# A change to a kernel

A Trainium2 kernel in raw Bass. Each change is traced through the code before it is run; then its result is given, and at the end why.

## The inputs

From the reference program:

~~~python
D_MODEL = 1024
BATCH = 1
SEQ = 256
DEPTH = 1
CHUNK = 64
RET_HEADS = 4
RET_DK = 128
RET_DV = 256
RET_QK_WIDTH = RET_HEADS * RET_DK
RET_V_WIDTH = RET_HEADS * RET_DV
LRU_WIDTH = 1024
LRU_BLOCKS = 4
LRU_BLOCK = LRU_WIDTH // LRU_BLOCKS
LRU_CONV = 4
LRU_C = 8.0
LRU_MIN_RAD = 0.9
LRU_MAX_RAD = 0.999
D_FF = 3 * D_MODEL
FFN_CONV = 3
ROPE_BASE = 10000.0
RMS_EPS = 1e-6
GN_EPS = 1e-6
IN_SIZES = (RET_QK_WIDTH, RET_QK_WIDTH, RET_V_WIDTH, RET_V_WIDTH,
            LRU_WIDTH, LRU_WIDTH, D_MODEL, D_MODEL)
D_IN = sum(IN_SIZES)
SPLIT_POINTS = tuple(sum(IN_SIZES[:i + 1]) for i in range(len(IN_SIZES) - 1))
DEPTH_2 = 2
D_MIX = D_MODEL
GLA_HEADS = 4
GLA_DV = 64
GLA_DK = GLA_DV // 2
GLA_GATE_RANK = 16
GLA_TAU = 16.0
GLA_CHUNK = 64
CONV_CH = D_MIX // 4
CONV_WIDTH = 31
SWA_Q_HEADS = 8
SWA_KV_HEADS = 2
SWA_HEAD_DIM = 64
SWA_WINDOW = 128
SWA_BLOCK = 128
D_FF_2 = 2816
LN_EPS = 1e-5
_drawn_inputs = setup_inputs
def setup_inputs(seed=0):
    out = dict(first_inputs(seed))
    for name, value in second_inputs(seed + 1).items():
        if name != "x":
            out[name + "_2"] = value
    return out
def setup_inputs(seed=0):
    import zlib
    import numpy as np
    out = dict(_drawn_inputs(seed))
    spreads = {}
    factors = {'merge_gate_b': 8.0,
     'ret_gn_w': 4.042,
     'lru_b_r': 52.164,
     'lru_b_i': 29.375,
     'ffn_conv_b': 2.881,
     'conv_ln_b_2': 3.617,
     'lru_conv_b': 3.187,
     'norm2_w': 2.786}
    for name, (base, spread) in spreads.items():
        noise = np.random.default_rng([zlib.crc32(name.encode()), seed]).standard_normal(out[name].shape)
        drawn = base * np.exp(spread * noise) if base else spread * noise
        out[name] = __import__('jax').numpy.asarray(drawn.astype(out[name].dtype))
    for name, factor in factors.items():
        out[name] = (out[name] * factor).astype(out[name].dtype)
    return out
~~~

## The kernel

This version passes the check below. Parts that the changes do not touch are left out, as marked.

~~~python
from contextlib import ExitStack
import numpy as np
import concourse.bass as bass
from concourse import mybir
F32 = mybir.dt.float32
F32R = mybir.dt.float32r
I32 = mybir.dt.int32
U8 = mybir.dt.uint8
ACT = mybir.ActivationFunctionType
ALU = mybir.AluOpType
AX = mybir.AxisListType.X
P = 128
T = 256
TT = T // P
D = 1024
KT = D // P
UC = 256
FT = UC // P
NS = 3
HEADS, DK, DV, CH = 4, 128, 256, 64
DFF1, DFF2 = 3072, 2816
NF1, NF2 = DFF1 // P, DFF2 // P
DIN2 = 2064
LAYERS = 2
SWH, SWD = 8, 64
GH, GDK, GDV = 4, 32, 64
TAPS = 31
LEV = 8
RMS_EPS = 1e-6
LN_EPS = 1e-5
SQ2PI = 0.7978845608028654
GELU_C = 0.044715
MAGIC = 12582912.0
# ... lines 34 to 42 left out
UL_DOWN_A = NF2
UL_MIX = NF2 + 12
UL_WOUT = UL_MIX + 9
UL_UP_B = UL_WOUT + 4
UL_DOWN_B = UL_UP_B + NF2
UL = UL_DOWN_B + 12
# ... lines 49 to 56 left out
GL_DOWN_A = NF2
GL_MIX = NF2 + 4
GL_WOUT = GL_MIX + 9
GL_UP_B = GL_WOUT + 4
GL_DOWN_B = GL_UP_B + NF2
GL = GL_DOWN_B + 4
TOTAL_UNITS = U1_END + LAYERS * UL
QUERY_UNITS = [U1_END + UL * l + UL_MIX + 5 + n for l in range(LAYERS) for n in range(2)]
PSM_SC, PSM_O, PSM_MEAN, PSM_VAR, PSM_1 = range(5)
(PSM_SWA, PSM_GLA, PSM_CROSS, PSM_L) = (0, 2, 10, 11)
PS7_N0, PS7_SINK, PS7_N1, PS7_NF, PS7_1 = range(5)
# ... lines 68 to 70 left out
BANK_MIX, BANK_WOUT, BANK_UP_B = NF2 % 3, (NF2 + 9) % 3, (NF2 + 13) % 3
VCOL = 128
V1 = {"norm1": 0, "gate_b": 8, "gn": 24, "lconv_w": 32, "lconv_b": 64, "b_r": 72, "b_i": 80, "lam": 88,
      "norm2": 96, "norm_f": 104}
V1B = {"fconv_w": 0, "fconv_b": 72}
VL = {"norm": 0, "conv_w": 48, "conv_b": 110, "ln_g": 112, "ln_b": 114, "gla_g": 116}
# ... lines 77 to 89 left out
        after = (a[:, None] > mid[None, :]) & (a[:, None] <= a[None, :])
        before = (a[:, None] > a[None, :]) & (a[:, None] <= mid[None, :])
# ... lines 92 to 111 left out
COLS, TABLE, MASKS = tables()
NKEEP = COLS["alibi"][1]
NFIRST = COLS["lev"][0]
def after(eng, s, n, e=0):
    if not isinstance(e, int):
        eng.wait_ge(s, e + n)
    elif n + e > 0:
        eng.wait_ge(s, n + e)
def build(nc, io, out):
    with ExitStack() as ctx:
        def sb(name, shape, dt=F32, scope=ctx):
            return scope.enter_context(nc.sbuf_tensor(name, shape, dt))
        def sem(name):
            return ctx.enter_context(nc.semaphore(name))
        x = sb("x", [P, KT, T])
        hn = sb("hn", [P, KT, T])
        sq = sb("sq", [P, KT, T])
# ... lines 129 to 134 left out
        def const(name):
            return keep[:, COLS[name][0]:COLS[name][1]]
        ident, means, headsel = const("ident"), const("means"), const("headsel")
        masks = sb("masks", [P, LEV, P], U8)
        vecs = sb("vecs", [P, 4, VCOL])
        var2, rstd2 = sb("var2", [P, 2]), sb("rstd2", [P, 2])
        var8, rstd8 = sb("var8", [P, 8]), sb("rstd8", [P, 8])
# ... lines 142 to 157 left out
        m1.close()
        x_in, x_scrap, x_out = (tile[:, :, :].rearrange("p (t a) n -> p t (a n)", t=TT) for tile in (hn, e3, sq))
        qk_raw, qk_sw, qk_rot = e_xl[:, :, 0:T], e2, e3
        xl, xc, la = e_xl, e2, e_xl[:, :, 3:T + 3]
        o_ret, g_ret, y_lru, i_gate = e5, e6, e7, e3
        h_lru, a_sq, ga, gb, gel, a_lru = e5, e6, e4, hn, hn, sq
        v_ret = e4[:, :, :].rearrange("p (t a) n -> p t (a n)", t=TT)
        st_ret = sq[:, :, :].rearrange("p a b -> p (a b)")
        masks_f32 = e7[:, 0:4, :].rearrange("p k n -> p (k n)")
        pos_i, ang_t, ang = e4[:, 0, :].bitcast(I32), e5, e6
# ... lines 168 to 184 left out
        gr, og, th2, sq2 = (sb(n, [P, 2, T], scope=m2) for n in ("gr", "og", "th2", "sq2"))
        m2.close()
        cg, cub = gu[:, :, 0, :], gu[:, :, 1, :]
        qe = sq[:, :, :].rearrange("p (t a) (b i) -> p t (a b) i", t=TT, b=2)
        lg, qs, ca, ks = (pt[:, a:a + 2 * n, :].rearrange("p (n b) i -> p n (b i)", b=2)
                          for a, n in ((0, 5), (10, 4), (18, 2), (22, 1)))
        ks = ks[:, 0, :]
        stream = [ctx.enter_context(nc.psum_tensor(f"stream{n}", [P, 512], F32)) for n in range(3)]
        psm = ctx.enter_context(nc.psum_tensor("psm", [P, 4, 512], F32))
        ps7 = ctx.enter_context(nc.psum_tensor("ps7", [P, 512], F32))
        raw_loaded = [sem(f"raw_loaded{s}") for s in range(NS)]
        w_hi_ready, w_split, unit_used = sem("w_hi_ready"), sem("w_split"), sem("unit_used")
        rg_done, group_evac = sem("rg_done"), sem("group_evac")
        psm_full, psm_free, ps7_full, ps7_free, stat_full = (sem(n) for n in (
            "psm_full", "psm_free", "ps7_full", "ps7_free", "stat_full"))
        x_loaded, ident_loaded, small_loaded, late_loaded, x_turned, x_stat, vecs_turned, out_turned, out_ready, out_stored = (
            sem(n) for n in ("x_loaded", "ident_loaded", "small_loaded", "late_loaded", "x_turned", "x_stat", "vecs_turned",
                             "out_turned", "out_ready", "out_stored"))
        pool_init, dve_chain, act_chain = sem("pool_init"), sem("dve_chain"), sem("act_chain")
        sq_sum, hb_ready = sem("sq_sum"), sem("hb_ready")
        x_ready, sq_ready, var_ready, rstd_ready, normed, a_hi_ready, a_split = (sem(n) for n in (
            "x_ready", "sq_ready", "var_ready", "rstd_ready", "normed", "a_hi_ready", "a_split"))
        mean_ready, var8_ready, rstd8_ready = sem("mean_ready"), sem("var8_ready"), sem("rstd8_ready")
        op_ready, op_hi_ready, op_split = sem("op_ready"), sem("op_hi_ready"), sem("op_split")
        th_ready, h_hi_ready, h_split, tap_ready, conv_done, csq_ready, cube_ready = (sem(n) for n in (
            "th_ready", "h_hi_ready", "h_split", "tap_ready", "conv_done", "csq_ready", "cube_ready"))
        ang_ready, trig_ready, swapped, rot_done, act_gate, lam_arg, lam_exp, lru_conv0, lru_act = (sem(n) for n in (
            "ang_ready", "trig_ready", "swapped", "rot_done", "act_gate", "lam_arg", "lam_exp", "lru_conv0", "lru_act"))
        o_sq, ge_sq, ge_cube, ge_th, ge_done, v_ready, sqrt_done = (sem(n) for n in (
            "o_sq", "ge_sq", "ge_cube", "ge_th", "ge_done", "v_ready", "sqrt_done"))
        ez_ready, glog_ready, lev_ready, e_ready, qe_ready, ke_ready, zeroed, gate_ready, sums_ready, pv_full, pt_full, pt_free = (sem(n) for n in (
            "ez_ready", "glog_ready", "lev_ready", "e_ready", "qe_ready", "ke_ready", "zeroed", "gate_ready", "sums_ready", "pv_full",
            "pt_full", "pt_free"))
        conv_full, centred, centred_var, conv_rstd = (sem(n) for n in (
            "conv_full", "centred", "centred_var", "conv_rstd"))
        og_sq, yc_ready, yc_sq, silu_in, silu_th, ss_ready, ss_exp, p_ready = (sem(n) for n in (
            "og_sq", "yc_ready", "yc_sq", "silu_in", "silu_th", "ss_ready", "ss_exp", "p_ready"))
        N_SMALL, N_LATE = 4, 3
        def rows(ap, r0=0, n=KT):
            return ap[r0:r0 + n * P, :].rearrange("(k p) n -> p k n", p=P)
        def pair2(bank):
            return bank.rearrange("p (a b) -> p a b", a=2)
        block = ctx.enter_context(nc.Block())
        @block.sync
        def _(sp):
            def fill(c, e, halves):
                s = c % NS
                if not (isinstance(e, int) and c + NS * e < NS):
                    after(sp, w_split, c - NS + 1, e * NS)
                for dst, src in halves(raw[s]):
                    sp.dma_start(dst, src).then_inc(raw_loaded[s], 16)
            def plain(src, n=KT):
                return lambda r: [(r[:, 0:4, :], src[:, 0:4, :]), (r[:, 4:n, :], src[:, 4:n, :])]
            def pair(first, second):
                return lambda r: [(r[:, :, 0:P], first), (r[:, :, P:UC], second)]
            def interleaved(first, second):
                return lambda r: [(r[:, :, SWD * (2 * j + g):SWD * (2 * j + g) + SWD], src[:, :, SWD * j:SWD * j + SWD])
                                  for j in range(2) for g, src in enumerate((first, second))]
            sp.dma_start(x_in, io["x"][0].rearrange("(t p) d -> p t d", p=P)).then_inc(x_loaded, 16)
            w_in = rows(io["w_in"][0])
            cols = [at + UC * i for at, m in ((0, 2), (512, 2), (1024, 4), (3072, 4), (4096, 4), (2048, 4))
                    for i in range(m)]
# ... lines 247 to 250 left out
            for name in ("lru_w_r", "lru_w_i"):
                fill(c, 0, plain(io[name][0].rearrange("b (k p) n -> p (b k) n", p=P)))
                c += 1
            for i in range(8):
                fill(c, 0, plain(w_in[:, :, 5120 + UC * i:5120 + UC * i + UC]))
                c += 1
            for name in ("w_ret_o", "w_lru_o", "w_out"):
                for i in range(4):
                    fill(c, 0, plain(rows(io[name][0])[:, :, UC * i:UC * i + UC]))
                    c += 1
            w_up = rows(io["ffn_w_up"][0])
            with sp.Fori(0, NF1 // 3) as i:
                for j in range(3):
                    fill(U1_UP + j, i, pair(w_up[:, :, bass.ds(i * (3 * P) + j * P, P)],
                                            w_up[:, :, bass.ds(i * (3 * P) + (j * P + DFF1), P)]))
            with sp.Fori(0, 2) as i:
                for j in range(6):
                    src = rows(io["ffn_w_down"][0], KT * P * (j % 3))
                    fill(U1_DOWN + j, i * 2, plain(src[:, :, bass.ds(i * 512 + UC * (j // 3), UC)]))
            def ffn(c, l, f):
                g_rows, u_rows = rows(io["ffn_w_gate_2"][l, f]), rows(io["ffn_w_up_2"][l, f])
                fill(c, 0, pair(g_rows[:, :, 0:P], u_rows[:, :, 0:P]))
                with sp.Fori(0, (NF2 - 1) // 3) as i:
                    for j in range(3):
                        at = bass.ds(i * (3 * P) + (j + 1) * P, P)
                        fill(c + 1 + j, i, pair(g_rows[:, :, at], u_rows[:, :, at]))
                with sp.Fori(0, 2) as i:
                    for j in range(6):
                        n = min(KT, NF2 - KT * (j % 3))
                        src = rows(io["ffn_w_down_2"][l, f], KT * P * (j % 3), n)
                        fill(c + NF2 + j, i * 2, plain(src[:, :, bass.ds(i * 512 + UC * (j // 3), UC)], n))
            for l in range(LAYERS):
                c0 = U1_END + UL * l
                ffn(c0, l, 0)
                c = c0 + UL_MIX
                wi = rows(io["w_in_2"][l])
                fill(c, 0, lambda r: [(r[:, 0:4, 0:P], wi[:, 0:4, 768:768 + P]), (r[:, 4:8, 0:P], wi[:, 4:8, 768:768 + P])])
                for n, col in enumerate((0, 784, 1040, 1808)):
# ... lines 289 to 297 left out
            for g in range(4):
                cols = slice(UC * g, UC * g + UC)
                sp.wait_ge(out_ready, g + 1)
                sp.dma_start(out[0].rearrange("(t p) d -> p t d", p=P)[:, :, cols], x_out[:, :, cols]).then_inc(out_stored, 16)
            sp.wait_ge(out_stored, 4 * 16)
        @block.gpsimd
        def _(pool):
# ... lines 305 to 309 left out
            def power_norm():
                for k in range(1, 6):
                    pool.wait_ge(sq_ready, KT * done["norm"] + k + 1)
                    if k > 1:
                        pool.wait_ge(sq_sum, 5 * done["norm"] + k - 1)
                    nc.gpsimd.tensor_tensor(sq[:, 0, :], sq[:, 0, :], sq[:, k, :], ALU.add).then_inc(sq_sum, 1)
                done["norm"] += 1
                inverse_root()
            def inverse_root():
                pool.wait_ge(var_ready, done["norm"] + 1)
                nc.gpsimd.tensor_tensor(rstd2[:, :], var2[:, :], mhalf[:, 0:1].broadcast_to([P, 2]),
                                        ALU.pow).then_inc(rstd_ready, 1)
            def power_heads(n):
                done["head"] += 1
                pool.wait_ge(var8_ready, done["head"])
                nc.gpsimd.tensor_tensor(rstd8[:, 0:n], var8[:, 0:n], mhalf[:, 0:1].broadcast_to([P, n]),
                                        ALU.pow).then_inc(rstd8_ready, 1)
# ... lines 327 to 353 left out
        def _(act):
            count = {"chain": 0, "normed": 0}
            def link(ins):
                count["chain"] += 1
                ins.then_inc(act_chain, 1)
                act.wait_ge(act_chain, count["chain"])
            def hi(c, e=0):
                if isinstance(e, int) and c + NS * e >= TOTAL_UNITS:
                    return
                s = c % NS
                queries = sum(q <= c and q % NS == s for q in QUERY_UNITS)
                after(act, raw_loaded[s], 32 * (c // NS + 1 + queries), e * 32)
                if not (isinstance(e, int) and c + NS * e < NS):
                    after(act, unit_used, c - NS + 1, e * NS)
                nc.scalar.activation(w_hi[s][:, :, :], raw[s][:, :, :], ACT.Copy).then_inc(w_hi_ready, 1)
            def squares(src, tiles=range(KT)):
                for k in tiles:
                    nc.scalar.activation(sq[:, k, :], src[:, k, :], ACT.Square).then_inc(sq_ready, 1)
            def x_squares(n):
                for k in range(KT):
                    act.wait_ge(x_ready, KT * n + k + 1)
                    squares(x, (k,))
            def bank_squares(unit, bank, n):
                act.wait_ge(unit_used, unit + 1)
                for f in range(FT):
                    nc.scalar.activation(sq[:, FT * n + f, :], bank[:, f * T:f * T + T], ACT.Square).then_inc(sq_ready, 1)
            def x_hi(n, group, col):
                for k in range(KT):
                    act.wait_ge(x_ready, KT * n + k + 1)
                    nc.scalar.activation(a_hi[:, k, :], x[:, k, :], ACT.Identity,
                                         scale=vecs[:, group, col + k:col + k + 1]).then_inc(a_hi_ready, 1)
                    squares(x, (k,))
            def norm_hi():
                for k in range(KT):
                    count["normed"] += 1
                    act.wait_ge(normed, count["normed"])
                    nc.scalar.activation(a_hi[:, k, :], hn[:, k, :], ACT.Copy).then_inc(a_hi_ready, 1)
            def operand_hi(dst, src, ready, used=0):
                act.wait_ge(*ready)
                after(act, unit_used, used)
                nc.scalar.activation(dst, src, ACT.Copy).then_inc(op_hi_ready, 1)
            def op(n):
                return op_ready, n
            act.dma_start(keep[:, 0:NFIRST], io["table"][:, 0:NFIRST]).then_inc(ident_loaded, 16)
            act.dma_start(sq[:, 0:2, :].rearrange("p a b -> p (a b)"), io["vec_rows"]).then_inc(small_loaded, 16)
            act.dma_start(pos_i, io["positions"].broadcast_to([P, T])).then_inc(small_loaded, 16)
            act.dma_start(sink_row[:, :], io["sink_row"]).then_inc(small_loaded, 16)
            act.dma_start(w2aug[:, :, :].rearrange("p l n -> p (l n)"), io["gate2"]).then_inc(small_loaded, 16)
            act.wait_ge(x_loaded, 16)
            for t in range(TT):
                nc.scalar.activation(x_scrap[:, t, :], x_in[:, t, :], ACT.Square,
                                     accum_out=ms2[:, t:t + 1]).then_inc(x_stat, 1)
            act.dma_start(ret_d[:, :, :].rearrange("p h n -> p (h n)"),
                          io["table"][:, COLS["ret"][0]:COLS["ret"][1]]).then_inc(late_loaded, 16)
            act.dma_start(masks_f32, io["masks"]).then_inc(late_loaded, 16)
            act.dma_start(keep[:, NFIRST:NKEEP], io["table"][:, NFIRST:NKEEP]).then_inc(late_loaded, 16)
            hi(0)
            norm_hi()
            hi(1)
            for u in range(4):
# ... lines 414 to 430 left out
            for k in range(KT):
                nc.scalar.activation(xc[:, k, :], xl[:, k, 3:3 + T], ACT.Identity,
                                     bias=vecs[:, 0, V1["lconv_b"] + k:V1["lconv_b"] + k + 1],
                                     scale=vecs[:, 0, V1["lconv_w"] + 24 + k:V1["lconv_w"] + 25 + k]).then_inc(lru_conv0, 1)
            for u in range(12, 16):
                hi(u + 2)
            operand_hi(b_hi[:, :, :], xc[:, :, :], op(1))
            act.wait_ge(psm_free, PSM_MEAN + 1)
            nc.scalar.activation(sq[:, :, :], o_ret[:, :, :], ACT.Square).then_inc(o_sq, 1)
            for n in range(4):
                u = 16 + n
# ... lines 442 to 497 left out
            def hidden_hi(j, e3, ready, before):
                after(act, ready, before + j + 1, e3)
                dst = h_hi[:, j, :] if isinstance(e3, int) else h_hi[:, bass.ds(e3 + j, 1), :].rearrange("p o n -> p (o n)")
                nc.scalar.activation(dst, hb[:, j % 3, :], ACT.Copy).then_inc(h_hi_ready, 1)
            def ff1_step(j, e, e3):
                def col(name, extra):
                    at = V1B[name] + extra + j
                    return vecs[:, 1, at:at + 1] if isinstance(e3, int) else vecs[:, 1, bass.ds(e3 + at, 1)]
# ... lines 506 to 516 left out
            def gelu_tanh(j, e3):
                after(act, cube_ready, j + 1, e3)
                nc.scalar.activation(th[:, j % 3, :], cub[:, j % 3, :], ACT.Tanh, scale=SQ2PI * GELU_C).then_inc(th_ready, 1)
# ... lines 520 to 533 left out
                def unit(j, e, e3):
                    after(act, group_evac, g0 + j + 1, e3)
                    nc.scalar.activation(th[:, j % 3, :], gu[:, j % 3, 0, :], ACT.Tanh, scale=0.5).then_inc(th_ready, 1)
                    if j:
                        hi(c0 + j + 3, e)
                    hidden_hi(j, e3, hb_ready, b0)
# ... lines 540 to 558 left out
                def bank(n):
                    return stream[(BANK_MIX + n) % 3]
                def read_out(n, *parts):
                    act.wait_ge(unit_used, cm + n + 1)
                    for dst, src, scale in parts:
                        ins = nc.scalar.activation(dst, src, ACT.Copy, scale=scale)
                    ins.then_inc(group_evac, 1)
# ... lines 566 to 591 left out
                def softmax_rows():
                    for n in range(2 * SWH):
                        yield n, ss[:, n, 0:T] if n < SWH else ss[:, n - SWH, T:384]
# ... lines 595 to 628 left out
            for g in range(4):
                act.wait_ge(out_turned, g + 1)
                nc.scalar.activation(x_out[:, :, UC * g:UC * g + UC], pair2(psm[:, g, :]), ACT.Copy).then_inc(out_ready, 1)
        @block.vector
        def _(dve):
            V = nc.vector
            chain = {"n": 0, "e": 0}
            count = {"a_lo": 0, "op_lo": 0}
            def mark(ins):
                chain["n"] += 1
                ins.then_inc(dve_chain, 1)
                return chain["n"]
            def link(ins):
                after(dve, dve_chain, mark(ins), chain["e"])
            def lo(c, e=0):
                if isinstance(e, int) and c + NS * e >= TOTAL_UNITS:
                    return
                s = c % NS
                after(dve, w_hi_ready, c + 1, e * NS)
                V.tensor_tensor(w_lo[s][:, :, :], raw[s][:, :, :], w_hi[s][:, :, :].bitcast(F32),
                                ALU.subtract).then_inc(w_split, 1)
            def operand_lo(dst, src, hi_part):
                count["op_lo"] += 1
                dve.wait_ge(op_hi_ready, count["op_lo"])
                V.tensor_tensor(dst, src, hi_part.bitcast(F32), ALU.subtract).then_inc(op_split, 1)
            def variance(st):
                dve.wait_ge(stat_full, st + 1)
                V.tensor_scalar(var2[:, :], ps7[:, 0:2], RMS_EPS, None, ALU.add).then_inc(var_ready, 1)
            def inv_rms(st, p7):
                if st is not None:
                    variance(st)
                dve.wait_ge(ps7_full, p7 + 1)
                V.tensor_copy(rb[:, :], ps7[:, T:2 * T]).then_inc(ps7_free, 1)
                dve.wait_ge(ps7_free, p7 + 1)
            def pre_norm(st, p7, group, col):
                inv_rms(st, p7)
                def lo_tile(k):
                    count["a_lo"] += 1
                    dve.wait_ge(a_hi_ready, count["a_lo"])
                    V.tensor_tensor(a_lo[:, k, :], hn[:, k, :], a_hi[:, k, :].bitcast(F32),
                                    ALU.subtract).then_inc(a_split, 1)
                for k in range(KT):
                    V.scalar_tensor_tensor(out=hn[:, k, :], in0=x[:, k, :], scalar=vecs[:, group, col + k:col + k + 1],
                                           in1=rb[:, :], op0=ALU.mult, op1=ALU.mult).then_inc(normed, 1)
                    if k >= 2:
                        lo_tile(k - 2)
                lo_tile(KT - 2)
                lo_tile(KT - 1)
            def x_lo(k, group, col):
                count["a_lo"] += 1
                dve.wait_ge(a_hi_ready, count["a_lo"])
                V.scalar_tensor_tensor(out=a_lo[:, k, :], in0=x[:, k, :], scalar=vecs[:, group, col + k:col + k + 1],
                                       in1=a_hi[:, k, :].bitcast(F32), op0=ALU.mult, op1=ALU.subtract).then_inc(a_split, 1)
            def branch(bank, n, group, col, scale, norms):
                dve.wait_ge(sq_ready, KT * norms + FT * n + FT)
                for f in range(FT):
                    k = FT * n + f
                    ins = V.tensor_scalar(hn[:, k, :], bank[:, f * T:f * T + T], vecs[:, group, col + k:col + k + 1], scale,
                                          ALU.mult, ALU.mult)
                ins.then_inc(group_evac, 1)
# ... lines 689 to 707 left out
            def half_log1p(dst, s, s2, e):
                link(V.tensor_scalar(s, e, 2.0, None, ALU.add))
                link(V.reciprocal(s, s))
                link(V.tensor_tensor(s, s, e, ALU.mult))
                link(V.tensor_tensor(s2, s, s, ALU.mult))
                link(V.tensor_scalar(dst, s2, 1.0 / 17, None, ALU.mult))
                for n in (15, 13, 11, 9, 7, 5, 3):
                    link(V.scalar_tensor_tensor(out=dst, in0=dst, scalar=1.0 / n, in1=s2, op0=ALU.add, op1=ALU.mult))
                link(V.scalar_tensor_tensor(out=dst, in0=dst, scalar=1.0, in1=s, op0=ALU.add, op1=ALU.mult))
            def angles(n):
                two_pi = 2 * np.pi
# ... lines 719 to 722 left out
                if n == 0:
                    link(V.tensor_copy(ang_t[:, 0, :], pos_i))
                    link(V.tensor_scalar(ang_t[:, 1, :], ang_t[:, 0, :], const("invf"), None, ALU.mult))
                r = ang[:, n, :]
                link(V.tensor_scalar(ang_t[:, 2, :], ang_t[:, 1, :], 1 / two_pi, shift, ALU.mult, ALU.add))
                link(V.tensor_scalar(ang_t[:, 2, :], ang_t[:, 2, :], MAGIC, -MAGIC, ALU.add, ALU.add))
                link(V.scalar_tensor_tensor(out=r, in0=ang_t[:, 2, :], scalar=-c1, in1=ang_t[:, 1, :],
                                            op0=ALU.mult, op1=ALU.add))
                for cn in (c2, c3):
                    link(V.scalar_tensor_tensor(out=r, in0=ang_t[:, 2, :], scalar=-cn, in1=r, op0=ALU.mult, op1=ALU.add))
                link(V.tensor_scalar(r, r, offset, 3.1415925, ALU.add, ALU.min))
                V.tensor_scalar(r, r, -3.1415925, None, ALU.max).then_inc(ang_ready, 1)
            dve.wait_ge(x_stat, TT)
            V.tensor_scalar(var2[:, :], ms2[:, :], 1 / D, RMS_EPS, ALU.mult, ALU.add).then_inc(var_ready, 1)
            for n in range(4):
                dve.wait_ge(x_turned, n + 1)
                V.tensor_copy(x[:, 2 * n:2 * n + 2, :], pair2(psm[:, n, :]))
            dve.wait_ge(vecs_turned, 1)
            V.tensor_copy(vecs[:, :, :], stream[2][:, :].rearrange("p (g c) -> p g c", g=4))
            lo(0)
            pre_norm(None, PS7_N0, 0, V1["norm1"])
            lo(1)
            for u in range(4):
                lo(u + 2)
                dve.wait_ge(swapped, 2 * u + 2)
                V.tensor_copy(qk_raw[:, 2 * u:2 * u + 2, :], pair2(stream[u % 3][:, :])).then_inc(group_evac, 1)
                if u == 0:
                    dve.wait_ge(small_loaded, 16 * N_SMALL)
                if u < 2:
                    angles(u)
            dve.wait_ge(trig_ready, 2)
            dve.wait_ge(group_evac, 4)
            def over_tiles(ap):
                return ap.rearrange("p (o n) -> p o n", o=1).broadcast_to([P, KT, T])
            for n in range(4):
                u = 4 + n
# ... lines 759 to 762 left out
                elif n == 2:
                    dve.wait_ge(dve_chain, rot1)
                    V.tensor_tensor(qk_rot[:, :, :], qk_raw, qk_sw[:, :, :], ALU.add).then_inc(rot_done, 1)
                lo(u + 2)
                dve.wait_ge(unit_used, u + 1)
                V.tensor_copy(v_ret[:, :, UC * n:UC * n + UC], pair2(stream[u % 3][:, :])).then_inc(group_evac, 1)
                if n == 3:
                    dve.wait_ge(late_loaded, 16 * N_LATE)
                    V.tensor_copy(masks[:, :, :].rearrange("p n i -> p (n i)"), masks_f32)
                    dve.wait_ge(ps7_full, PS7_SINK + 1)
                    V.tensor_copy(sinks[:, :, :], ps7[:, 0:LAYERS * 16].rearrange("p (l n) -> p l n", l=LAYERS)).then_inc(ps7_free, 1)
                    for dst, name, m in ((0, "b_r", 16), (16, "gate_b", 16), (32, "gn", 8)):
                        V.tensor_scalar(half_b[:, dst:dst + m], vecs[:, 0, V1[name]:V1[name] + m], 0.5, None, ALU.mult)
                    lam = vecs[:, 0, V1["lam"]:V1["lam"] + KT]
                    link(V.tensor_scalar(sp_t[:, 3, :], lam, -1.0, None, ALU.mult))
                    V.tensor_tensor(sp_t[:, 0, :], lam, sp_t[:, 3, :], ALU.max).then_inc(lam_arg, 1)
                    V.tensor_scalar(sp_t[:, 2, :], lam, 0.0, 4.0, ALU.min, ALU.mult)
            dve.wait_ge(rot_done, 1)
            link(V.memset(xl[:, :, 0:3], 0.0))
            for n in range(4):
                u = 8 + n
                lo(u + 2)
                dve.wait_ge(unit_used, u + 1)
                V.tensor_copy(xl[:, 2 * n:2 * n + 2, 3:3 + T], pair2(stream[u % 3][:, :])).then_inc(group_evac, 1)
                if n == 0:
                    dve.wait_ge(lam_exp, 1)
                    half_log1p(sp_t[:, 5, :], sp_t[:, 3, :], sp_t[:, 4, :], sp_t[:, 1, :])
                    link(V.scalar_tensor_tensor(out=sp4[:, :], in0=sp_t[:, 5, :], scalar=-8.0, in1=sp_t[:, 2, :],
                                                op0=ALU.mult, op1=ALU.add))
                if n == 2:
# ... lines 793 to 797 left out
            for n in range(4):
                u = 12 + n
                lo(u + 2)
                dve.wait_ge(unit_used, u + 1)
                V.tensor_copy(y_lru[:, 2 * n:2 * n + 2, :], pair2(stream[u % 3][:, :])).then_inc(group_evac, 1)
# ... lines 803 to 826 left out
            def heads(tile, b):
                return tile[:, 4 * b:4 * b + 4, :].rearrange("p (h d) n -> p h d n", h=2)
            def over_halves(b):
                return psm[:, b, :].rearrange("p (h o n) -> p h o n", h=2, o=1).broadcast_to([P, 2, 2, T])
# ... lines 831 to 923 left out
            def hidden_lo(j, e3, h0):
                after(dve, h_hi_ready, h0 + j + 1, e3)
                def tile(t):
                    return t[:, j, :] if isinstance(e3, int) else t[:, bass.ds(e3 + j, 1), :].rearrange("p o n -> p (o n)")
                V.tensor_tensor(tile(h_lo), hb[:, j % 3, :], tile(h_hi).bitcast(F32), ALU.subtract).then_inc(h_split, 1)
            def gated(j, e3, th0, val, factor, ready):
                after(dve, th_ready, th0 + j + 1, e3)
                link(V.scalar_tensor_tensor(out=ab[:, j % 3, :], in0=th[:, j % 3, :], scalar=1.0, in1=factor,
                                            op0=ALU.add, op1=ALU.mult))
                V.scalar_tensor_tensor(out=hb[:, j % 3, :], in0=ab[:, j % 3, :], scalar=0.5, in1=val,
                                       op0=ALU.mult, op1=ALU.mult).then_inc(ready, 1)
            def ff1_step(j, e, e3):
                def col(tap):
                    at = V1B["fconv_w"] + NF1 * tap + j
                    return vecs[:, 1, at:at + 1] if isinstance(e3, int) else vecs[:, 1, bass.ds(e3 + at, 1)]
# ... lines 939 to 953 left out
            def ff1_product(j, e3):
                gated(j, e3, 0, stream[j % 3][:, T:2 * T], cg[:, j % 3, :], group_evac)
# ... lines 956 to 982 left out
            x_lo(KT - 1, 2, 0)
            def ffn(c0, g0, bank0, h0, st, p7, group, col, norms):
                def unit(j, e, e3):
                    after(dve, unit_used, c0 + j + 1, e3)
                    V.tensor_tensor(gu[:, j % 3, :, :], pair2(stream[(bank0 + j) % 3][:, :]),
                                    rb[:, :].rearrange("p (o n) -> p o n", o=1).broadcast_to([P, 2, T]),
                                    ALU.mult).then_inc(group_evac, 1)
                    if j >= 2:
                        lo(c0 + j + 2, e)
                    gated(j, e3, h0, gu[:, j % 3, 1, :], gu[:, j % 3, 0, :], hb_ready)
                    if j:
                        hidden_lo(j - 1, e3, h0)
# ... lines 995 to 1012 left out
            for l in range(LAYERS):
# ... lines 1014 to 1016 left out
                def vec(name, k):
                    return vecs[:, group, VL[name] + k:VL[name] + k + 1]
# ... lines 1019 to 1023 left out
                def bank(n):
                    return stream[(BANK_MIX + n) % 3]
# ... lines 1026 to 1055 left out
                def window_scores(b):
                    dve.wait_ge(psm_full, psm0 + PSM_SWA + b + 1)
                    for n in range(4):
                        head = (n % 2) * 4 + 2 * b + n // 2
                        ins = V.scalar_tensor_tensor(out=ss[:, 4 * b + n, :], in0=const("alibi"), scalar=2.0 ** -(head + 1),
                                                     in1=psm[:, n, 0:384], op0=ALU.mult, op1=ALU.add)
                    ins.then_inc(psm_free, 1)
# ... lines 1063 to 1112 left out
                def over_tiles2(ap):
                    return ap.rearrange("p (o n) -> p o n", o=1).broadcast_to([P, 2, T])
# ... lines 1115 to 1150 left out
                for n in range(4):
                    lo(cm + 11 + n)
                    branch(stream[(BANK_WOUT + n) % 3], n, group, 24, 1.0, 5 + 6 * l)
                dve.wait_ge(group_evac, g0 + GL_WOUT + 4)
                post_norm(st0 + ST_G3, ps70 + PS7_G3, (group, 32))
                ffn(c0 + UL_UP_B, g0 + GL_UP_B, BANK_UP_B, h0 + NF2, st0 + ST_G4, ps70 + PS7_G4, group, 40, 7 + 6 * l)
                post_norm(st0 + ST_G5, ps70 + PS7_G5, (group + 1, 0) if l < LAYERS - 1 else None)
        @block.tensor
        def _(pe):
            seen = {"norm": 0}
            def mm(dst, lhs, rhs, start, stop):
                return nc.tensor.matmul(dst, lhs, rhs, start=start, stop=stop, skip_group_check=True)
            def split_unit(c, e=0):
                after(pe, w_split, c + 1, e * NS)
            def feature_major(s, dst, tiles, hi_t, lo_t, first, last, kts=range(KT), ready=None):
                for n, (lhs, at) in enumerate(tiles):
                    for k in kts:
                        if ready and n == 0:
                            ready(k)
                        to = dst[:, at:at + T]
                        begin, end = first and n == 0 and k == kts[0], last and n == len(tiles) - 1 and k == kts[-1]
                        mm(to, lhs(w_hi[s], k), hi_t[:, k, :], begin, False)
                        mm(to, lhs(w_hi[s], k), lo_t[:, k, :], False, False)
                        ins = mm(to, lhs(w_lo[s], k), hi_t[:, k, :], False, end)
                return ins
            def block_cols(f):
                return lambda w, k: w[:, k, f * P:f * P + P]
            BOTH = [(block_cols(0), 0), (block_cols(1), T)]
            def token_major(s, dst, col, width, at, begin, tiles=range(TT)):
                for t in tiles:
                    to = dst[:, at + t * width:at + t * width + width]
                    tok = slice(t * P, t * P + P)
                    for k in range(KT):
                        w = slice(col, col + width)
                        mm(to, a_hi[:, k, tok], w_hi[s][:, k, w], begin and t == 0 and k == 0, False)
                        mm(to, a_lo[:, k, tok], w_hi[s][:, k, w], False, False)
                        ins = mm(to, a_hi[:, k, tok], w_lo[s][:, k, w], False, t == TT - 1 and k == KT - 1)
                return ins
            def bank_free(g, e3=0, back=2):
                after(pe, group_evac, g - back, e3)
            def a_ready(n):
                return lambda k: pe.wait_ge(a_split, KT * n + k + 1)
            def mean_squares(p7):
                seen["norm"] += 1
                after(pe, ps7_free, p7)
                pe.wait_ge(sq_sum, 5 * seen["norm"])
                for k in (0, KT - 2, KT - 1):
                    pe.wait_ge(sq_ready, KT * (seen["norm"] - 1) + k + 1)
                    for t in range(TT):
                        ins = mm(ps7[:, t:t + 1], sq[:, k, t * P:t * P + P], means[:, 0:1], k == 0 and t == 0,
                                 k == KT - 1 and t == TT - 1)
                ins.then_inc(stat_full, 1)
            def inverse_rms():
                pe.wait_ge(rstd_ready, seen["norm"] + 1)
                for t in range(TT):
                    ins = mm(ps7[:, T + t * P:T + t * P + P], rstd2[:, t:t + 1].broadcast_to([P, P]), ident, t == 0, t == 1)
                ins.then_inc(ps7_full, 1)
            def norm(p7):
                mean_squares(p7)
                inverse_rms()
            pe.wait_ge(ident_loaded, 16)
            pe.wait_ge(x_loaded, 16)
            for k in range(KT):
                for t in range(TT):
                    at = (k % 2) * T + t * P
                    ins = nc.tensor.transpose(psm[:, k // 2, at:at + P], x_in[:, t, k * P:k * P + P], ident)
                if k % 2:
                    ins.then_inc(x_turned, 1)
            pe.wait_ge(small_loaded, 16 * N_SMALL)
            staged = sq[:, 0:2, :].rearrange("p a (b c) -> p (a b) c", b=2)
            for n in range(4):
                ins = nc.tensor.transpose(stream[2][:, n * P:n * P + P], staged[:, n, :], ident)
            ins.then_inc(vecs_turned, 1)
            inverse_rms()
            def project(c, g, bank, hi_t, lo_t, ready=None):
                split_unit(c)
                bank_free(g)
                feature_major(c % NS, bank, BOTH[0:1], hi_t, lo_t, True, False, ready=ready)
                ins = feature_major(c % NS, bank, BOTH[1:2], hi_t, lo_t, False, True)
                ins.then_inc(unit_used, 1)
            for u in range(8):
                if u < 4:
                    project(u, u, stream[u % 3], a_hi, a_lo, a_ready(0) if u == 0 else None)
                else:
                    split_unit(u)
                    bank_free(u)
                    token_major(u % NS, stream[u % 3], 0, UC, 0, True).then_inc(unit_used, 1)
                if u == 4:
                    pe.wait_ge(ps7_free, PS7_SINK)
                    pe.wait_ge(pool_init, 2)
                    mm(ps7[:, 0:LAYERS * 16], ones_row[:, :], sink_row[:, :], True, True).then_inc(ps7_full, 1)
            for u in range(8, 20):
                project(u, u, stream[u % 3], a_hi, a_lo)
                if u == 9:
                    pe.wait_ge(rot_done, 1)
                    for h in range(HEADS):
                        mm(psm[:, h, 0:T], qk_rot[:, 4 + h, 0:P], qk_rot[:, h, :], True, False)
                        ins = mm(psm[:, h, T:384], qk_rot[:, 4 + h, P:T], qk_rot[:, h, P:T], False, True)
                    ins.then_inc(psm_full, 1)
                if u == 11:
                    pe.wait_ge(psm_free, PSM_O)
                    for h in range(HEADS):
                        for d in range(2):
                            v = slice(h * DV + d * P, h * DV + d * P + P)
                            mm(psm[:, h, d * T:d * T + T], v_ret[:, 0, v], st_ret[:, 384 * h:384 * h + T], d == 0, False)
                            ins = mm(psm[:, h, d * T + P:d * T + T], v_ret[:, 1, v], st_ret[:, 384 * h + T:384 * h + 384],
                                     False, d == 1)
                    ins.then_inc(psm_full, 1)
                if u in (13, 16):
                    pe.wait_ge(psm_free, PSM_O + 1)
                    if u == 16:
                        pe.wait_ge(o_sq, 1)
                    src = o_ret if u == 13 else sq
                    after(pe, ps7_free, PS7_N1)
                    for t in range(TT):
# ... lines 1266 to 1306 left out
            def hidden(c, e, g, e3, bank, ready=None):
                split_unit(c, e)
                bank_free(g, e3)
                feature_major(c % NS, bank, BOTH[0:1], a_hi, a_lo, True, False, ready=ready)
                ins = feature_major(c % NS, bank, BOTH[1:2], a_hi, a_lo, False, True)
                ins.then_inc(unit_used, 1)
# ... lines 1313 to 1332 left out
            def two_units(c, g, banks, hi_t, lo_t, ready):
                for n in range(2):
                    split_unit(c + n)
                    bank_free(g + n)
                for k in range(KT):
                    ready(k)
                    for n in range(2):
                        ins = feature_major((c + n) % NS, banks[n], BOTH, hi_t, lo_t, k == 0, k == KT - 1, kts=(k,))
                        if k == KT - 1:
                            ins.then_inc(unit_used, 1)
# ... lines 1343 to 1356 left out
            for l in range(LAYERS):
# ... lines 1358 to 1363 left out
                def bank(n):
                    return stream[(BANK_MIX + n) % 3]
                def psm_ready(n):
                    pe.wait_ge(psm_free, psm0 + n)
                def cols(tile, n):
                    return tile[:, n * P:n * P + P]
# ... lines 1370 to 1381 left out
                psm_ready(0)
                pe.wait_ge(late_loaded, 16 * N_LATE)
                lev = const("lev")
                for t in range(TT):
# ... lines 1386 to 1394 left out
                def head(tile, h):
                    return tile[GDK * h:GDK * h + GDK]
# ... lines 1397 to 1409 left out
                def window_scores(b):
                    psm_ready(PSM_SWA + b)
                    pe.wait_ge(e_ready, TT * (l + 1))
                    pe.wait_ge(group_evac, gm + 6 + b)
                    for n in range(4):
                        half, j = n % 2, 2 * b + n // 2
                        part = slice(SWD * half, SWD * half + SWD)
                        mm(psm[:, n, 0:T], qs[part, j, P:T], ks[part, :], True, False)
                        ins = mm(psm[:, n, T:384], qs[part, j, 0:P], ks[part, 0:P], False, True)
                    ins.then_inc(psm_full, 1)
# ... lines 1420 to 1422 left out
                def probabilities(r):
                    for n in range(12 * r, 12 * r + 12):
                        src = cols(ss[:, n // 2, 0:T], n % 2) if n < 2 * SWH else ss[:, n - 2 * SWH, T:384]
                        ins = nc.tensor.transpose(cols(stream[n // 4 % 3], n % 4), src, ident)
                    ins.then_inc(pt_full, 1)
# ... lines 1428 to 1470 left out
                def window_out(heads):
                    for h in heads:
                        f, part = h // 2, slice(SWD * (h % 2), SWD * (h % 2) + SWD)
                        half, j = h // 4, h % 4
                        slot = 4 * (j // 2) + 2 * (j % 2) + half
                        at = (f % 2) * T
                        v = slice(SWD * half, SWD * half + SWD)
                        mm(psm[part, f // 2, at:at + P], vs[:, 0, v], pt[:, 16 + slot, :], f % 2 == 0, False)
                        for t in range(TT):
                            ins = mm(psm[part, f // 2, at + P:at + T], vs[:, t, v], pt[:, 2 * slot + t, :], False,
                                     f % 2 == 1 and t == 1)
                    return ins
# ... lines 1483 to 1508 left out
                def branch_ready(k):
                    pe.wait_ge(op_split, 7 + 3 * l + min(k // 2 + 1, 3))
# ... lines 1511 to 1516 left out
            for g in range(4):
                for f in range(FT):
# ... lines 1519 to 1522 left out
                    for t in range(TT):
                        at = t * UC + f * P
                        ins = nc.tensor.transpose(psm[:, g, at:at + P], x[:, k, t * P:t * P + P], ident)
                ins.then_inc(out_turned, 1)
def kernel(**inputs):
    import concourse.bacc as bacc
    from concourse.bass_utils import run_bass_kernel_spmd as run
    def rows(name, *index):
        return np.asarray(inputs[name])[index].reshape(-1, P)
    vec_rows = np.zeros((P, 4, VCOL), np.float32)
# ... lines 1533 to 1556 left out
    io = {name: nc.dram_tensor(f"in_{name}", a.shape, mybir.dt.from_np(a.dtype), kind="ExternalInput").ap()
          for name, a in sent.items()}
    out = nc.dram_tensor("out", (1, T, D), F32, kind="ExternalOutput").ap()
# ... lines 1560 to 1563 left out
~~~

## The check

Each version is built for the chip and then run in the instruction-level simulator with its race detector on. The run must end, and the outputs must be finite and agree with the reference within bounds. A version can fail by a data race, a semaphore race, a deadlock, NaN or inf, wrong values, a read of memory that it has not written, or a refusal by the build. The simulator fills memory that was never written with NaN and refuses most reads of bytes that still belong to an earlier tile. The race detector takes semaphore waits and drains, with what follows from them, as order. Queue order serves between TensorE's matmuls and transposes, except in the row-tile case below; on another engine it does not order a compute instruction's write after an earlier compute instruction's read, whatever the distance. It also counts as data races, when nothing orders them, two engines on one PSUM bank and 32-partition quadrant, reads included; two matmuls from different row tiles of one tiling mode into one bank and quadrant; and two Pool instructions in which different Q7 cores both read or both write the same 16 partitions, the cores being counted from each operand's start partition. A wait on an engine's compute instruction covers its earlier compute instructions. Most reads of SBUF or PSUM bytes last written under another tensor's name are refused, padding included.

## Change 1, to the kernel above

~~~diff
--- before.py
+++ after.py
@@ -197,8 +197,8 @@
         rg_done, group_evac = sem("rg_done"), sem("group_evac")
         psm_full, psm_free, ps7_full, ps7_free, stat_full = (sem(n) for n in (
             "psm_full", "psm_free", "ps7_full", "ps7_free", "stat_full"))
-        x_loaded, ident_loaded, small_loaded, late_loaded, x_turned, x_stat, vecs_turned, out_turned, out_ready, out_stored = (
-            sem(n) for n in ("x_loaded", "ident_loaded", "small_loaded", "late_loaded", "x_turned", "x_stat", "vecs_turned",
+        x_loaded, ident_loaded, vecs_loaded, small_loaded, late_loaded, x_turned, x_stat, vecs_turned, out_turned, out_ready, out_stored = (
+            sem(n) for n in ("x_loaded", "ident_loaded", "vecs_loaded", "small_loaded", "late_loaded", "x_turned", "x_stat", "vecs_turned",
                              "out_turned", "out_ready", "out_stored"))
         pool_init, dve_chain, act_chain = sem("pool_init"), sem("dve_chain"), sem("act_chain")
         sq_sum, hb_ready = sem("sq_sum"), sem("hb_ready")
@@ -219,7 +219,7 @@
             "conv_full", "centred", "centred_var", "conv_rstd"))
         og_sq, yc_ready, yc_sq, silu_in, silu_th, ss_ready, ss_exp, p_ready = (sem(n) for n in (
             "og_sq", "yc_ready", "yc_sq", "silu_in", "silu_th", "ss_ready", "ss_exp", "p_ready"))
-        N_SMALL, N_LATE = 4, 3
+        N_SMALL, N_LATE = 3, 3
         def rows(ap, r0=0, n=KT):
             return ap[r0:r0 + n * P, :].rearrange("(k p) n -> p k n", p=P)
         def pair2(bank):
@@ -395,7 +395,7 @@
             def op(n):
                 return op_ready, n
             act.dma_start(keep[:, 0:NFIRST], io["table"][:, 0:NFIRST]).then_inc(ident_loaded, 16)
-            act.dma_start(sq[:, 0:2, :].rearrange("p a b -> p (a b)"), io["vec_rows"]).then_inc(small_loaded, 16)
+            act.dma_start(sq[:, 0:2, :].rearrange("p a b -> p (a b)"), io["vec_rows"]).then_inc(vecs_loaded, 16)
             act.dma_start(pos_i, io["positions"].broadcast_to([P, T])).then_inc(small_loaded, 16)
             act.dma_start(sink_row[:, :], io["sink_row"]).then_inc(small_loaded, 16)
             act.dma_start(w2aug[:, :, :].rearrange("p l n -> p (l n)"), io["gate2"]).then_inc(small_loaded, 16)
@@ -662,6 +662,8 @@
                 dve.wait_ge(ps7_free, p7 + 1)
             def pre_norm(st, p7, group, col):
                 inv_rms(st, p7)
+                normalise(group, col)
+            def normalise(group, col):
                 def lo_tile(k):
                     count["a_lo"] += 1
                     dve.wait_ge(a_hi_ready, count["a_lo"])
@@ -737,10 +739,11 @@
             for n in range(4):
                 dve.wait_ge(x_turned, n + 1)
                 V.tensor_copy(x[:, 2 * n:2 * n + 2, :], pair2(psm[:, n, :]))
+            inv_rms(None, PS7_N0)
+            lo(0)
             dve.wait_ge(vecs_turned, 1)
             V.tensor_copy(vecs[:, :, :], stream[2][:, :].rearrange("p (g c) -> p g c", g=4))
-            lo(0)
-            pre_norm(None, PS7_N0, 0, V1["norm1"])
+            normalise(0, V1["norm1"])
             lo(1)
             for u in range(4):
                 lo(u + 2)
@@ -1216,12 +1219,12 @@
                     ins = nc.tensor.transpose(psm[:, k // 2, at:at + P], x_in[:, t, k * P:k * P + P], ident)
                 if k % 2:
                     ins.then_inc(x_turned, 1)
-            pe.wait_ge(small_loaded, 16 * N_SMALL)
+            inverse_rms()
+            pe.wait_ge(vecs_loaded, 16)
             staged = sq[:, 0:2, :].rearrange("p a (b c) -> p (a b) c", b=2)
             for n in range(4):
                 ins = nc.tensor.transpose(stream[2][:, n * P:n * P + P], staged[:, n, :], ident)
             ins.then_inc(vecs_turned, 1)
-            inverse_rms()
             def project(c, g, bank, hi_t, lo_t, ready=None):
                 split_unit(c)
                 bank_free(g)
@@ -1238,6 +1241,7 @@
                 if u == 4:
                     pe.wait_ge(ps7_free, PS7_SINK)
                     pe.wait_ge(pool_init, 2)
+                    pe.wait_ge(small_loaded, 16 * N_SMALL)
                     mm(ps7[:, 0:LAYERS * 16], ones_row[:, :], sink_row[:, :], True, True).then_inc(ps7_full, 1)
             for u in range(8, 20):
                 project(u, u, stream[u % 3], a_hi, a_lo)
~~~

### Trace

1. The diff, hunk by hunk.
   - Semaphores: `vecs_loaded` is added beside `small_loaded`.
   - `N_SMALL` goes from 4 to 3.
   - ACT queue: the `vec_rows` DMA into `sq[:, 0:2, :]` now increments `vecs_loaded`. The DMAs for `pos_i`, `sink_row` and `w2aug` stay on `small_loaded`.
   - DVE helper: `pre_norm` is cut into `inv_rms` followed by the new `normalise`, which holds the eight-tile loop over `hn`, `x`, `vecs`, `rb` and `a_lo`.
   - DVE prologue: the order becomes `inv_rms(None, PS7_N0)`, `lo(0)`, wait on `vecs_turned`, copy into `vecs`, `normalise`.
   - PE prologue: `inverse_rms()` (ps7 columns 256 to 511) moves before the four transposes into `stream[2]`, which now wait on `vecs_loaded`.
   - PE at u == 4: a wait on `small_loaded` is added before the sink matmul.

2. Semaphore counts. Three DMAs at 16 each bring `small_loaded` to 48, and `16 * N_SMALL` is 48, so the DVE wait in trip u == 0 and the PE wait at u == 4 both ask for the full sum. `vecs_loaded` has one DMA and a wait for 16. The Trainium skill's DMA page says only the full increment means that all data has landed, and both semaphores are waited at their full value. No partial count is used.

3. Does each small operand still have its wait? `pos_i` is read in `angles(0)`, after `dve.wait_ge(small_loaded, 16 * N_SMALL)`. `sink_row` is read by `mm(ps7[:, 0:LAYERS * 16], ones_row[:, :], sink_row[:, :], ...)`, now directly behind the added wait. The early PE wait also covered `w2aug`. Its consumer is in left-out GLA lines of the layer loop, and any PE read there stands behind the u == 4 wait. The staged rows in `sq` are read after `pe.wait_ge(vecs_loaded, 16)`. These places are covered.

4. Can the new PE order deadlock? `inverse_rms()` waits for `rstd_ready` >= 1. Pool produces it after `var_ready` >= 1, and DVE raises that right after `x_stat` reaches 2. ACT raises `x_stat` from the loaded `x_in`. None of these needs `vecs_turned`. PE then needs only the `vec_rows` DMA. DVE in `inv_rms` waits for `ps7_full` >= 1, which PE supplies before the transposes. `lo(0)` needs `w_hi_ready` >= 1 from ACT's `hi(0)`, which needs only `raw_loaded[0]` at 32; `norm_hi` comes after it. Every wait is supplied by work that does not depend on it, so there is no cycle.

5. Do the moved accesses collide in PSUM? PE writes ps7 in `inverse_rms`, while DVE may be reading psm banks 0 to 3, which are other banks. DVE reads `ps7[:, T:2 * T]` after `ps7_full` >= 1, while PE may be writing `stream[2]`, again another bank. DVE reads `stream[2]` after `vecs_turned`. The next ps7 write is the sink matmul behind `pe.wait_ge(ps7_free, PS7_SINK)`, a value of 1 that the `rb` copy gives. Different banks or a wait separate each pair.

6. Could u = 2 overwrite `stream[2]` while DVE reads it? `bank_free(2)` asks for `group_evac` >= 0, which is no wait. However, u = 0 runs `a_ready(0)`, asking for `a_split` up to 8. Those increments come from DVE instructions issued after the `vecs` copy, and a wait on an engine's compute instruction covers its earlier compute instructions. The line `pe.wait_ge(a_split, KT * n + k + 1)` closes it.

7. What orders DVE's own chain in the old code? It ran `V.tensor_copy(vecs[:, :, :], stream[2]...)`, then `lo(0)`, then `pre_norm`. Inside `inv_rms` the `rb` copy carried `.then_inc(ps7_free, 1)`, followed by `dve.wait_ge(ps7_free, p7 + 1)`. With p7 = 0 that is a wait for 1 on a DVE instruction later than the `vecs` copy. It therefore covered the writes of `x`, `vecs`, `w_lo[0]` and `rb` together.

8. What does that wait cover now? The issue order on DVE is:
   - four copies into `x`;
   - wait `ps7_full` >= 1, copy into `rb`, inc `ps7_free`, wait `ps7_free` >= 1;
   - wait `w_hi_ready` >= 1, subtract into `w_lo[0]`;
   - wait `vecs_turned` >= 1, copy into `vecs`;
   - `normalise(0, 0)`.

   `x` and `rb` remain covered. The `vecs` copy is now after the wait and carries no increment of its own.

9. Does anything inside `normalise` wait before reading `vecs`? Defining `lo_tile` emits nothing. Trip k = 0 is `V.scalar_tensor_tensor(out=hn[:, 0, :], in0=x[:, 0, :], scalar=vecs[:, 0, 0:1], in1=rb[:, :], ...)` with no wait before it. Trip k = 1 reads `vecs[:, 0, 1:2]`, and k = 2 reads `vecs[:, 0, 2:3]`, also with no wait. The first wait is in `lo_tile(0)`, `a_hi_ready` >= 1, reached after the k = 2 instruction. ACT gives it after `normed` >= 1, so it orders the `vecs` copy before trips 3 to 7, the last included. Trips 0, 1 and 2 stay bare.

10. Could the neighbouring waits still order that pair? `vecs_turned` is raised by PE before the copy issues and says nothing of the copy's completion. `w_hi_ready` and `ps7_free` are met earlier still. The Trainium skill's VectorE page states that the DRAIN does not make a same-engine read-after-write safe, and that a [P,1] scalar operand produced by the instruction just before was read stale in every trial. The pair here has that form: the copy writes columns that the very next DVE instruction takes as its scalar. The 512-element copy into `vecs` and the scalar read at column 0 share bytes in all 128 partitions. This is an unordered write and read.

11. Remaining places. The other callers of `pre_norm` still get `inv_rms` then `normalise`, with `vecs` long written. DVE's write of `hn` over `x_in` stands behind `x_turned` >= 4 and `x_stat` >= 2, both waited earlier. `lo(0)` touches only `raw[0]`, `w_hi[0]` and `w_lo[0]`, with `w_hi_ready` waited. Operand kinds and sizes are unchanged, and no SBUF is added.

12. Weighing. The bare `vecs` read in trips 0 to 2 occurs on every schedule, at the start of the kernel, before any projection. Stale or unwritten scalars could also give NaN if execution overlapped that way, but the missing order is what the race detector meets first. The forecast is a data race on `vecs`, between the DVE copy from `stream[2]` and the first `scalar_tensor_tensor` of `normalise`.

Verdict before the run: it fails with a data race (chance of passing: 4 in 100).

### Result

The version failed with a data race.

~~~text
RaceCondition: Single-core race (core 0)
READ(vecs) without proper synchronization with prior op WRITE(vecs) which is DVE instruction #8, but this READ is only synchronized with DVE instructions through #6.
Prior Instruction I-2767 : DVE TensorCopy wait:S[vecs_turned]>=1 out=[dt.float32@vecs_set:[[512, 128], [1, 512]]] in=[dt.float32@stream2_set:[[512, 128], [1, 512]]] 
Current Instruction I-2768 : DVE TensorScalarPtr out=[dt.float32@hn_set:[[2048, 128], [1, 256]]] in=[dt.float32@x_set:[[2048, 128], [1, 256]], dt.float32@vecs_set:[[512, 128], [1, 1]], dt.float32@rb_set:[[256, 128], [1, 256]]] op0=AluOpType.mult reverse0=False op1=AluOpType.mult reverse1=False apply_transpose=False is_tensor_scalar_addr=False is_scalar_tensor_tensor=True is_tensor_tensor_scan=False negate_second_output=False  update:S[normed]++1
~~~

## Trying a fix

Step 9 found it. DVE instruction #8 is the copy from `stream[2]` into `vecs`. The first `scalar_tensor_tensor` of `normalise` is synchronized only through #6, the `rb` copy covered by `ps7_free`. A completion wait must stand between #8 and that read; `link` supplies it.

~~~diff
--- before.py
+++ after.py
@@ -743,5 +743,5 @@
             lo(0)
             dve.wait_ge(vecs_turned, 1)
-            V.tensor_copy(vecs[:, :, :], stream[2][:, :].rearrange("p (g c) -> p g c", g=4))
+            link(V.tensor_copy(vecs[:, :, :], stream[2][:, :].rearrange("p (g c) -> p g c", g=4)))
             normalise(0, V1["norm1"])
             lo(1)
~~~

`link` makes the copy increment `dve_chain` and DVE wait for the new count, so all trips of `normalise` read finished scalars. The wait also covers `x`, `rb` and `w_lo[0]`. It cannot deadlock, because the copy needs only `vecs_turned`. Later links take their counts from `chain["n"]`, which moves along by one. The remaining risk is a left-out line that uses a fixed `dve_chain` count or relied on the old `small_loaded` wait; both seem unlikely. Chance of passing: 93 in 100.

The patched version passed the check.

The run confirms that the `link` wait closes the race on `vecs` and that no fault hidden behind it shows in the simulator; the patched version was not run on a chip. The patch cures the fault and keeps the whole change. It gives up only the overlap of the copy with the first trips, which need its result. The forecast's remark on left-out lines is a guess, and the printed code shows no second place to mend.

## Why change 1 failed

The rule comes from the check: a DVE read after an earlier DVE write needs a wait that covers the write, or a drain, between the two; queue order does not serve. Before the change the `vecs` copy stood ahead of `pre_norm`, so the wait on `ps7_free` inside `inv_rms` covered it.

The Trainium skill's VectorE page says that the DRAIN does not make a same-engine read-after-write safe. Its measured stale cases between two VectorE instructions are a `tensor_reduce` statistic and the tail of a tile, while here the bare reads take the first three of 512 columns. Whether a chip would return stale values there is not run and not settled.

The trace in hindsight. Steps 8 and 9 decided it, listing the DVE order after the `ps7_free` wait and finding trips 0 to 2 bare. The recount agrees, once the `var2` instruction ahead of step 8's list is counted: seven DVE instructions precede the copy, and the sixth is the last one covered.

Step 10 is false in "The pair here has that form": the page measured a `[P,1]` result of `tensor_reduce` and a ScalarE accumulator output, whereas this scalar is column 0 of a 512-column copy.

Step 3's remark on the consumer of `w2aug` rested on left-out lines. The patched version passed, so the simulator found no fault in the moved `inverse_rms()`, the split semaphores or the later `small_loaded` wait.

To carry over. When a DVE write is moved past a helper that ends in a wait on its own engine's increment, check whether that wait was the only one covering the write before its next DVE reader; a wait on another engine's semaphore placed before the write does not replace it.
